# A change to a kernel

A Trainium2 kernel in Tile. Each change is traced through the code before it is run; then its result is given, and at the end why.

## The inputs

From the reference program:

~~~python
D_MODEL = 1024
BATCH = 1
SEQ = 2048
DEPTH = 1
MIX_WIDTH = D_MODEL
RWKV_WIDTH = MIX_WIDTH // 2
RWKV_HEAD_DIM = 64
RWKV_HEADS = RWKV_WIDTH // RWKV_HEAD_DIM
RWKV_DECAY_LORA = 64
RWKV_AAA_LORA = 64
RWKV_GATE_LORA = 128
RWKV_GN_EPS = 64e-5
GLA_WIDTH = MIX_WIDTH - RWKV_WIDTH
GLA_HEADS = 4
GLA_DV = GLA_WIDTH // GLA_HEADS
GLA_DK = GLA_DV // 2
GLA_KEY_WIDTH = GLA_HEADS * GLA_DK
GLA_GATE_LORA = 16
GLA_GATE_TEMP = 16.0
GLA_CHUNK = 64
CONV_WIDTH = 3
PLE_DIM = 256
D_FF = -(-8 * D_MODEL // (3 * 256)) * 256
NORM_EPS = 1e-6
RWKV_SPLITS = (RWKV_WIDTH, 2 * RWKV_WIDTH, 3 * RWKV_WIDTH,
               3 * RWKV_WIDTH + 2 * RWKV_DECAY_LORA,
               3 * RWKV_WIDTH + 2 * RWKV_DECAY_LORA + RWKV_AAA_LORA)
RWKV_IN_WIDTH = RWKV_SPLITS[-1] + RWKV_GATE_LORA
GLA_SPLITS = (2 * GLA_KEY_WIDTH + GLA_WIDTH, 2 * GLA_KEY_WIDTH + 2 * GLA_WIDTH)
GLA_IN_WIDTH = GLA_SPLITS[-1] + 2 * GLA_GATE_LORA
IN_WIDTH = RWKV_IN_WIDTH + GLA_IN_WIDTH
~~~

The reference program's inputs, by name, type and shape:

~~~text
x: float32 [1, 2048, 1024]
p: float32 [1, 1, 2048, 256]
norm_mix_pre: float32 [1, 1024]
norm_mix_post: float32 [1, 1024]
norm_ffn_pre: float32 [1, 1024]
norm_ffn_post: float32 [1, 1024]
norm_ple: float32 [1, 1024]
w_in: float32 [1, 1024, 3424]
rwkv_mu: float32 [1, 1856]
rwkv_w0: float32 [1, 2, 512]
rwkv_w_up: float32 [1, 2, 64, 512]
rwkv_a0: float32 [1, 512]
rwkv_a_up: float32 [1, 64, 512]
rwkv_g_up: float32 [1, 128, 512]
rwkv_k_k: float32 [1, 512]
rwkv_k_a: float32 [1, 512]
rwkv_r_k: float32 [1, 8, 64]
rwkv_ln_w: float32 [1, 512]
rwkv_ln_b: float32 [1, 512]
gla_conv: float32 [1, 3, 1, 1024]
gla_a_up: float32 [1, 2, 16, 256]
gla_a_b: float32 [1, 2, 256]
gla_norm: float32 [1, 128]
w_out: float32 [1, 1024, 1024]
ffn_gate: float32 [1, 1024, 2816]
ffn_up: float32 [1, 1024, 2816]
ffn_down: float32 [1, 2816, 1024]
ple_proj: float32 [1, 256, 1024]
ple_gate: float32 [1, 1024, 1024]
ple_gate_b: float32 [1, 1024]
~~~

## The kernel

This version passes the check below. Parts that the changes do not touch are left out, as marked.

~~~python
from contextlib import ExitStack
import concourse.bass as bass
import concourse.tile as tile
from concourse import mybir
from concourse.masks import make_identity
F32 = mybir.dt.float32
F32R = mybir.dt.float32r
U8 = mybir.dt.uint8
BF16 = mybir.dt.bfloat16
AF = mybir.ActivationFunctionType
ALU = mybir.AluOpType
PSUM = bass.MemoryType.PSUM
DRAM = bass.MemoryType.DRAM
T = 2048
D = 1024
KT = 8
NQ = 4
TQ = 512
XW = TQ + 2
NFT = 27
DFF = 2816
NFF = DFF // 128
KAPPA = 0.6065306597126334
EPS = 1e-6
GN_EPS = 64e-5
FT_W, FT_AL, FT_G = 0, 1, 2
def ft_rkv(i, p):
    return 3 + 4 * i + p
FT_Q, FT_K, FT_V, FT_GG = 15, 17, 19, 23
PV_MU = 0
PV_W0 = 15
PV_A0 = 23
PV_KK = 27
PV_KA = 31
PV_RK = 35
PV_LNW = 39
PV_LNB = 43
PV_CONV = 47
PV_AB = 71
PV_GN = 75
NPV = 76
class K:
    pass
def mm3(nc, out, ah, al, bh, bl, start, stop, **kw):
    nc.tensor.matmul(out, ah, bh, start=start, stop=False, **kw)
    nc.tensor.matmul(out, ah, bl, start=False, stop=False, **kw)
    nc.tensor.matmul(out, al, bh, start=False, stop=stop, **kw)
def setup(ctx, tc, k):
    nc = tc.nc
    c = ctx.enter_context(tc.tile_pool(name="const", bufs=1))
    k.const = c
    k.ident = c.tile([128, 128], F32, name="ident")
    make_identity(nc, k.ident)
    k.pv = c.tile([128, NPV], F32, name="pv")
    nc.sync.dma_start(k.pv, k.a["pv"])
    k.dT = c.tile([128, 4, 2, 32], F32, name="dT")
def col(k, i, n=1):
    return k.pv[:, i:i + n]
def phase_a(ctx, tc, k):
    nc = tc.nc
    V, S, G = nc.vector, nc.scalar, nc.gpsimd
    pool = lambda name, bufs=1, **kw: ctx.enter_context(tc.tile_pool(name=name, bufs=bufs, **kw))
# ... lines 63 to 67 left out
    pp = pool("pa", 1)
# ... lines 69 to 72 left out
    mu1 = c.tile([128, 15], F32, name="mu1")
    V.tensor_scalar(mu1, col(k, PV_MU, 15), -1.0, 1.0, op0=ALU.mult, op1=ALU.add)
    muh = c.tile([128, 15], F32, name="muh")
    V.tensor_scalar(muh, col(k, PV_MU, 15), 0.5, None, op0=ALU.mult)
    w0h = c.tile([128, 8], F32, name="w0h")
    V.tensor_scalar(w0h, col(k, PV_W0, 8), 0.5, None, op0=ALU.mult)
    a0h = c.tile([128, 4], F32, name="a0h")
    V.tensor_scalar(a0h, col(k, PV_A0, 4), -0.5, None, op0=ALU.mult)
    kks = c.tile([128, 4], F32, name="kks")
    V.tensor_scalar(kks, col(k, PV_KK, 4), 0.7071067811865476, None, op0=ALU.mult)
    ka1 = c.tile([128, 4], F32, name="ka1")
    V.tensor_scalar(ka1, col(k, PV_KA, 4), -0.5, 1.0, op0=ALU.mult, op1=ALU.add)
    kah = c.tile([128, 4], F32, name="kah")
    V.tensor_scalar(kah, col(k, PV_KA, 4), -0.5, None, op0=ALU.mult)
    bo = c.tile([128, 128], F32, name="bo")
# ... lines 88 to 90 left out
    m64 = [c.tile([128, TQ], BF16, name=f"m64_{d}") for d in range(2)]
# ... lines 92 to 95 left out
    m128 = c.tile([128, TQ], BF16, name="m128")
    V.memset(m128, 1.0)
    v4 = m128.rearrange("p (c t) -> p c t", t=128)
    V.memset(v4[0:64, :, 0:1], 0.0)
    V.memset(v4[64:128, :, 127:128], 0.0)
    sg16 = c.tile([128, 1], F32, name="sg16")
    V.memset(sg16[0:64], 0.0625)
    V.memset(sg16[64:128], -0.0625)
    nmix = c.tile([128, D], F32, name="nmix")
    nc.sync.dma_start(nmix, a["norm_mix_pre"].to_broadcast([128, D]))
    wup = c.tile([128, 512], F32, name="wup")
    nc.sync.dma_start(wup, a["w_up"])
    aup = c.tile([96, 512], F32, name="aup")
    nc.sync.dma_start(aup, a["a_up"])
    gup = c.tile([128, 512], F32, name="gup")
    nc.sync.dma_start(gup, a["g_up"])
    msk = c.tile([128, 8, 128], U8, name="msk")
    mf = pp.tile([128, TQ], F32, tag="u", bufs=2, name="mf")[:, :128]
    mg = pp.tile([128, TQ], F32, tag="u", bufs=2, name="mg")[:, :128]
    LV = [64, 32, 16, 8, 4, 2, 1]
    V.tensor_copy(msk[:, 7, :], k.ident)
    prev = None
    for li, n in enumerate([128] + LV):
        nb = 128 // n
# ... lines 120 to 122 left out
        G.affine_select(v, v, pattern=[[-n, nb], [0, n]], compare_op=ALU.is_ge, fill=0.0, base=0, channel_multiplier=1)
        G.affine_select(v, v, pattern=[[n, nb], [0, n]], compare_op=ALU.is_gt, fill=0.0, base=n, channel_multiplier=-1)
        if li > 0:
            d = pp.tile([128, TQ], F32, tag="s", bufs=2, name="mdiff")[:, :128]
# ... lines 127 to 129 left out
    kz = [c.tile([128, TQ], F32, name=f"kz{li}") for li in range(7)]
    for li in range(7):
        G.memset(kz[li], 0.0)
    SF = c.tile([64, 4, 128], F32, name="SF")
    V.memset(SF, 0.0)
    def weights(ft):
        wr = wp.tile([128, KT, 128], F32, tag="wr", name="wr")
        nc.sync.dma_start(wr, a["w_in"][ft])
        wh = wp.tile([128, KT, 128], F32R, tag="wh", name="wh")
        S.copy(wh, wr)
        wl = wp.tile([128, KT, 128], F32R, tag="wl", name="wl")
        G.tensor_sub(wl, wr, wh.bitcast(F32))
        return wh, wl
    def make_xn(q):
        t0 = q * TQ
        xh = xp.tile([128, KT, XW], F32R, tag="xh", bufs=k.xbufs, name="xh")
        xl = xp.tile([128, KT, XW], F32R, tag="xl", bufs=k.xbufs, name="xl")
        for i in range(5):
            n = 128 if i < 4 else 2
            xt = xp.tile([128, D], F32, tag="xt", bufs=2, name="xt")
# ... lines 150 to 158 left out
            st = xp.tile([128, 2], F32, tag="st", bufs=4, name="st")
            jk = xp.tile([128, D], BF16, tag="jk", bufs=1, name="jk")
# ... lines 161 to 164 left out
            if i < 4:
                for g in range(2):
                    pt = ps2.tile([128, 512], F32, tag="ps2", name="pt")
# ... lines 168 to 173 left out
            else:
                pt = ps2.tile([128, 512], F32, tag="ps2", name="pt")
# ... lines 176 to 182 left out
    NB = [(0, 258), (258, 256)]
    def zmat(ft, x):
        wh, wl = weights(ft)
        xh, xl = x
        z = zp.tile([128, XW], F32, tag="z", name="z")
        for c0, n in NB:
            pz = ps.tile([128, 512], F32, tag="psz", name="pz")
            for j in range(KT):
                mm3(nc, pz[:, :n], wh[:, j], wl[:, j], xh[:, j, c0:c0 + n], xl[:, j, c0:c0 + n], j == 0, j == KT - 1)
            S.copy(z[:, c0:c0 + n], pz[:, :n])
        return z
    def mixed(z, i, out):
        s = pp.tile([128, TQ], F32, tag="s", bufs=2, name="s")
        G.tensor_add(s, z[:, 0:TQ], z[:, 2:TQ + 2])
        V.tensor_scalar(out, z[:, 1:TQ + 1], mu1[:, i:i + 1], None, op0=ALU.mult)
        V.scalar_tensor_tensor(out, s, muh[:, i:i + 1], out, op0=ALU.mult, op1=ALU.add)
        return out
    def tokmajor(f, dst):
        pt = ps2.tile([128, 512], F32, tag="ps2", name="pt")
        for j in range(4):
            nc.tensor.transpose(pt[:, 128 * j:128 * j + 128], f[:, 128 * j:128 * j + 128], k.ident)
        S.copy(dst, pt)
    def lora(q, x):
        tw = lp.tile([128, TQ], F32, tag="tw", name="tw")
        mixed(zmat(FT_W, x), 0, tw)
        S.activation(tw, tw, AF.Tanh)
        al = lp.tile([128, TQ], F32, tag="al", name="al")
        mixed(zmat(FT_AL, x), 1, al)
        sg = lp.tile([128, TQ], F32, tag="sg", name="sg")
        mixed(zmat(FT_G, x), 2, sg)
        S.activation(sg, sg, AF.Tanh, scale=0.5)
        V.tensor_scalar(sg, sg, 0.5, 0.5, op0=ALU.mult, op1=ALU.add)
        return tw, al, sg
    def rwkv_pair(q, p, x, lo):
# ... lines 217 to 219 left out
        t = lambda tag, bufs=1: pp.tile([128, TQ], F32, tag=tag, bufs=bufs, name=tag)
        cs = slice(p * 128, p * 128 + 128)
# ... lines 222 to 224 left out
        pg = ps2.tile([128, 512], F32, tag="ps2", name="pg")
# ... lines 226 to 236 left out
        pa = ps2.tile([128, 512], F32, tag="ps2", name="pa")
        nc.tensor.matmul(pa, aup[0:64, cs], al[0:64], start=True, stop=True)
        ta = t("ta")
        S.activation(ta, pa, AF.Tanh, bias=a0h[:, p:p + 1], scale=-0.5)
        sq = t("sq")
        S.activation(sq, kr, AF.Square, scale=col(k, PV_KK + p))
        pss = ps2.tile([128, 512], F32, tag="ps2", name="pss")
        nc.tensor.matmul(pss, bo, sq, start=True, stop=True)
        V.tensor_scalar(sq, pss, 1e-24, None, op0=ALU.max)
        S.activation(sq, sq, AF.Ln)
        S.activation(sq, sq, AF.Exp, scale=-0.5)
# ... lines 248 to 258 left out
        V.scalar_tensor_tensor(rk[h0], r[h0], rks[h0], P1[h0], op0=ALU.mult, op1=ALU.mult)
        V.scalar_tensor_tensor(rk[h1], r[h1], rks[h1], P0[h1], op0=ALU.mult, op1=ALU.mult)
        pb = ps2.tile([128, 512], F32, tag="ps2", name="pb")
        nc.tensor.matmul(pb, bo, rk, start=True, stop=True)
        bv = t("out", 2)
# ... lines 264 to 266 left out
        for d in range(2):
            pu = ps2.tile([128, 512], F32, tag="ps2", name="pu")
# ... lines 269 to 276 left out
            E = pp.tile([128, 8, 65], F32, tag="E", bufs=2, name="E")
# ... lines 278 to 282 left out
            st = pp.tile([128, 8, 2, 64], F32, tag="st", bufs=3, name="st")
# ... lines 284 to 286 left out
            st = pp.tile([128, 8, 2, 64], F32, tag="st", bufs=3, name="st")
# ... lines 288 to 290 left out
    def conv(z, i, out, eng):
        t = gp.tile([128, TQ], F32, tag="cv", bufs=1, name="cv")
        w = lambda j: col(k, PV_CONV + 8 * j + i)
        S.activation(t, z[:, 1:TQ + 1], AF.Identity, scale=w(1))
        V.scalar_tensor_tensor(t, z[:, 0:TQ], w(0), t, op0=ALU.mult, op1=ALU.add)
        V.scalar_tensor_tensor(t, z[:, 2:TQ + 2], w(2), t, op0=ALU.mult, op1=ALU.add)
        s = gp.tile([128, TQ], F32, tag="cs", bufs=2, name="cs")
        S.activation(s, t, AF.Tanh, scale=0.5)
        V.scalar_tensor_tensor(out, s, 1.0, t, op0=ALU.add, op1=ALU.mult)
    def gla(q, x, al):
        ts_ = slice(q * TQ, q * TQ + TQ)
        t = lambda tag, bufs=1, n=TQ: gp.tile([128, n], F32, tag=tag, bufs=bufs, name=tag)
        for i in range(2):
            ab = gp.tile([128, 2, TQ], F32, tag="ab", name="ab")
            bx = gp.tile([128, 2, TQ], F32, tag="bx", name="bx")
            for hh in range(2):
                h = 2 * i + hh
                pg = ps2.tile([128, 512], F32, tag="ps2", name="pgl")
# ... lines 309 to 341 left out
    def gla_head(q, h, b, q2, k2, vt):
        t = lambda tag, bufs=1: gp.tile([128, TQ], F32, tag=tag, bufs=bufs, name=tag)
        F_, B_ = slice(0, 64), slice(64, 128)
# ... lines 345 to 347 left out
        S.activation(qh, b, AF.Exp, scale=sg16)
# ... lines 349 to 353 left out
        S.activation(kh, kh, AF.Exp, scale=0.0625)
# ... lines 355 to 357 left out
        kt = t("kt", 1)
        tokmajor(kh, kt)
        sc = t("sc", 2)
        for li in (7, 0, 1, 2, 3, 4, 5, 6):
            pl = ps2.tile([128, 512], F32, tag="ps2", name="pl")
# ... lines 363 to 385 left out
            if li == 7:
                V.tensor_tensor(w4(sc), w4(pl), mk7, op=ALU.mult)
            else:
                V.copy_predicated(w4(sc), mk, w4(pl))
        po = ps2.tile([128, 512], F32, tag="ps2", name="po")
        pi = ps2.tile([128, 512], F32, tag="ps2", name="pi")
        for j in range(4):
            js = slice(128 * j, 128 * j + 128)
            nc.tensor.matmul(pi[:, js], kt[:, js], vt[:, js], start=True, stop=True)
        ib = t("ot", 1)
        S.copy(ib[B_], pi[B_])
        nc.sync.dma_start(k.d["ib"][h, :, 4 * q:4 * q + 4], w4(ib)[B_])
        for j in range(4):
            js = slice(128 * j, 128 * j + 128)
            nc.tensor.matmul(po[:, js], sc[:, js], vt[:, js], start=True, stop=False)
            nc.tensor.matmul(po[:, js], qh[F_, js], SF[:, h, :], start=False, stop=True)
            V.scalar_tensor_tensor(SF[:, h, :], SF[:, h, :], k.dec[F_, h, 4 * q + j:4 * q + j + 1], pi[F_, js], op0=ALU.mult, op1=ALU.add)
        ot = t("ot", 1)
        S.activation(ot, po, AF.Copy, scale=1.0 / 64.0)
        nc.sync.dma_start(k.d["o"][q * TQ:q * TQ + TQ, 128 * h:128 * h + 128].rearrange("(j p) f -> p j f", p=128), w4(ot))
    mk7 = k.ident.unsqueeze(1).to_broadcast([128, 4, 128])
    x = make_xn(0)
    for q in range(NQ):
# ... lines 409 to 420 left out
def phase_b(ctx, tc, k):
    nc = tc.nc
    V, S, G = nc.vector, nc.scalar, nc.gpsimd
    pool = lambda name, bufs=1, **kw: ctx.enter_context(tc.tile_pool(name=name, bufs=bufs, **kw))
    c = pool("cb")
    xp = pool("xb", 8)
    ip = pool("ib", 2)
    np_ = pool("nb", 1)
    sp = pool("sb", 2)
    yp = pool("yb", 1)
    ps = pool("psc", 4, space=PSUM)
    psf = pool("psf", 2, space=PSUM)
    mask = []
    for d in range(2):
        m = c.tile([128, 2, 64], F32, name=f"gm{d}")
        V.memset(m, 1.0)
        sgn = 1 if d == 0 else -1
        for hh in range(2):
            for b, op in ((0, ALU.is_gt), (1, ALU.is_ge)):
                v = m[64 * hh:64 * hh + 64, b, :]
                G.affine_select(v, v, pattern=[[sgn, 64]], compare_op=op, fill=0.0, base=0, channel_multiplier=-sgn)
        mask.append(m)
    i64 = c.tile([128, 64], F32, name="i64")
    V.tensor_copy(i64[0:64], k.ident[0:64, 0:64])
    V.tensor_copy(i64[64:128], k.ident[64:128, 64:128])
    NW = 2
    wpi = []
    for i in range(NW):
        w = c.tile([128, 2, 4, 128], F32, name=f"wpi{i}")
        V.memset(w, 0.0)
        V.tensor_copy(w[64:128, 0, :, 64:128], i64[64:128].unsqueeze(1).to_broadcast([64, 4, 64]))
        V.tensor_copy(w[0:64, 1, :, 0:64], i64[0:64].unsqueeze(1).to_broadcast([64, 4, 64]))
        wpi.append(w)
    ubd = [c.tile([128, 32, 128], F32, name=f"ubd{i}") for i in range(1)]
    for u in ubd:
        G.memset(u, 0.0)
    HR = [slice(0, 64), slice(64, 128)]
    adt = []
    for i in range(2):
        ad = c.tile([128, 8, 2, 64], F32, name=f"ad{i}")
        for h in range(2):
            V.tensor_copy(ad[HR[h], :, h, :], i64[HR[h]].unsqueeze(1).to_broadcast([64, 8, 64]))
        adt.append(ad)
    wi = ai = 0
    rows = lambda h, b: slice(64 * h + 32 * b, 64 * h + 32 * b + 32)
    cA, cJ = (2, 3), (0, 5)
    orders = (range(4), range(3, -1, -1))
    def grams(p, d):
        lst = np_.tile([128, 32, 32], F32, tag="lst", name="lst")
        X = {}
        for gi in orders[d]:
            cs = slice(8 * gi, 8 * gi + 8)
            ar = ip.tile([128, 8, 2, 64], F32, tag="ar", name="ar")
            nc.sync.dma_start(ar, k.d["ar"][p, d, :, cs])
            bk = ip.tile([128, 8, 2, 64], F32, tag="bk", name="bk")
            nc.sync.dma_start(bk, k.d["bk"][p, d, :, cs])
            x = xp.tile([128, 8, 6, 64], F32, tag="x", name="x")
            X[gi] = x
            for c4 in range(2):
                sl = slice(4 * c4, 4 * c4 + 4)
                for h in range(2):
                    pg = ps.tile([128, 4, 2, 64], F32, tag="ps", name="pg")
                    for j in range(4):
                        nc.tensor.matmul(pg[:, j], bk[HR[h], 4 * c4 + j], ar[HR[h], 4 * c4 + j], start=True, stop=True)
                    o = x[:, sl, 2:0:-1, :] if h == 0 else x[:, sl, 3:5, :]
                    V.tensor_tensor(o, pg, mask[d].unsqueeze(1).to_broadcast([128, 4, 2, 64]), op=ALU.mult)
                pt = ps.tile([128, 4, 2, 64], F32, tag="ps", name="pt")
                for j in range(4):
                    nc.tensor.transpose(pt[:, j], bk[:, 4 * c4 + j], k.ident)
                for h in range(2):
                    S.copy(x[:, sl, cJ[h], :], pt[:, :, h, :])
            for h in range(2):
                for b in range(2):
                    S.copy(lst[rows(h, b), cs, :], x[rows(h, b), :, cA[h], 32 * b:32 * b + 32])
        return X, lst
    def inverse(p, d, X, lst):
        f, g = (0, 1) if d == 0 else (1, 0)
        L = np_.tile([128, 32, 32], F32, tag="L", name="L")
        V.transpose(L, lst.rearrange("p c t -> p t c"))
        U = np_.tile([128, 32, 32], F32, tag="U", name="U")
        V.tensor_copy(U, L)
        tmp = np_.tile([128, 256], F32, tag="tmp", name="tmp")
        E = k.sube
        for s in range(1, 31):
            n = 31 - s
            tv = tmp[:, :n * s].rearrange("p (t u) -> p t u", u=s)
            if d == 0:
                lc, ur, uo = L[:, s + 1:32, s:s + 1], U[:, s:s + 1, 0:s], U[:, s + 1:32, 0:s]
            else:
                q = 31 - s
                lc, ur, uo = L[:, 0:q, q:q + 1], U[:, q:q + 1, q + 1:32], U[:, 0:q, q + 1:32]
            E.tensor_tensor(tv, lc.to_broadcast([128, n, s]), ur.to_broadcast([128, n, s]), op=ALU.mult)
            E.tensor_tensor(uo, uo, tv, op=ALU.add)
        V.memset(U.rearrange("p t s -> p (t s)")[:, 0:1024:33], 1.0)
        ub = ubd[0]
        for h in range(2):
            for b in range(2):
                r = rows(h, b)
                V.transpose(ub[r, :, 64 * h + 32 * b:64 * h + 32 * b + 32].rearrange("p c t -> p t c"), U[r])
        for h in range(2):
            G.memset(ub[rows(h, g), :, 64 * h + 32 * f:64 * h + 32 * f + 32], 0.0)
        un = np_.tile([128, 32, 32], F32, tag="L", name="un")
        V.transpose(un.rearrange("p c s -> p s c"), U.rearrange("p t s -> p s t"))
        qs = np_.tile([128, 32, 32], F32, tag="qs", name="qs")
        for half in range(2):
            hs = slice(16 * half, 16 * half + 16)
            pq = ps.tile([128, 16, 32], F32, tag="ps", name="pq")
            for cc in range(16):
                ch = 16 * half + cc
                for h in range(2):
                    nc.tensor.matmul(pq[rows(h, g), cc], X[ch // 8][rows(h, f), ch % 8, cA[h], 32 * g:32 * g + 32], un[rows(h, f), ch], start=True, stop=True)
            for h in range(2):
                S.copy(qs[rows(h, g), hs], pq[rows(h, g)])
            pq = ps.tile([128, 16, 32], F32, tag="ps", name="pq")
            for cc in range(16):
                ch = 16 * half + cc
                for h in range(2):
                    gc = slice(64 * h + 32 * g, 64 * h + 32 * g + 32)
                    nc.tensor.matmul(pq[rows(h, f), cc], qs[rows(h, g), ch], ub[rows(h, g), ch, gc], start=True, stop=True)
            for h in range(2):
                gc = slice(64 * h + 32 * g, 64 * h + 32 * g + 32)
                S.copy(ub[rows(h, f), hs, gc], pq[rows(h, f)])
        return ub
    def vgroup(p, cs):
        sv = sp.tile([128, 2, 8, 64], F32, tag="sv", bufs=3, name="sv")
        nc.sync.dma_start(sv[64:128, 0], k.d["v"][2 * p, :, cs])
        nc.sync.dma_start(sv[0:64, 1], k.d["v"][2 * p + 1, :, cs])
        return sv
    def chain(p, d, X, ub, yacc):
        nonlocal wi, ai
        order = list(orders[d])
        gs = lambda gi: slice(8 * gi, 8 * gi + 8)
        SV = {order[0]: vgroup(p, gs(order[0]))}
        first = 0 if d == 0 else 7
        for h in range(2):
            V.memset(SV[order[0]][HR[h], h, first], 0.0)
        for n, gi in enumerate(order):
            cs = gs(gi)
            x = X[gi]
            if n < 3:
                SV[order[n + 1]] = vgroup(p, gs(order[n + 1]))
            for h in range(2):
                nc.sync.dma_start(x[HR[h], :, cA[h], :], k.d["ar"][p, d, HR[h], cs, 0, :])
            ad = adt[ai % 2]
            ai += 1
            for h in range(2):
                nc.sync.dma_start(ad[HR[h], :, 1 - h, :], k.d["ar"][p, d, HR[h], cs, 1, :])
            pf = [psf.tile([128, 8, 64], F32, tag=f"pf{h}", name="pf") for h in range(2)]
            for c4 in (range(2) if d == 0 else range(1, -1, -1)):
                sl = slice(4 * c4, 4 * c4 + 4)
                pt = ps.tile([128, 4, 128], F32, tag="ps", name="pt1")
                for j in range(4):
                    nc.tensor.transpose(pt[:, j], x[:, 4 * c4 + j, 2:4, :], k.ident)
                t1 = sp.tile([128, 4, 128], F32, tag="t1", name="t1")
                S.copy(t1, pt)
                pw = ps.tile([128, 4, 128], F32, tag="ps", name="pw")
                for j in range(4):
                    nc.tensor.matmul(pw[:, j], ub[:, 8 * gi + 4 * c4 + j], t1[:, j], start=True, stop=True)
                w = wpi[wi % NW]
                wi += 1
                for h in range(2):
                    S.copy(w[HR[h], h], pw[HR[h]])
                H = []
                for h in range(2):
                    ph = ps.tile([128, 4, 128], F32, tag="ps", name="ph")
                    for j in range(4):
                        nc.tensor.matmul(ph[:, j], w[:, h, j], x[:, 4 * c4 + j, 4 * h:4 * h + 2, :], start=True, stop=True)
                    Ht = sp.tile([128, 4, 128], F32, tag=f"H{h}", name="Ht")
                    V.tensor_tensor(Ht[HR[h]], ph[HR[h]], ad[HR[h], sl].rearrange("p c b t -> p c (b t)"), op=ALU.add)
                    S.copy(Ht[HR[1 - h]], ph[HR[1 - h]])
                    H.append(Ht)
                for j in (range(4) if d == 0 else range(3, -1, -1)):
                    ch = 8 * gi + 4 * c4 + j
                    nx = ch + 1 if d == 0 else ch - 1
                    for h in range(2):
                        nc.tensor.matmul(pf[h][:, 4 * c4 + j], H[h][:, j], SV[gi][:, h, ch % 8], start=True, stop=True)
                        if 0 <= nx < 32:
                            dc = k.dT[HR[h], p, d, ch:ch + 1]
                            if h == 0:
                                V.tensor_scalar(SV[nx // 8][HR[h], h, nx % 8], pf[h][HR[h], 4 * c4 + j], dc, None, op0=ALU.mult)
                            else:
                                S.activation(SV[nx // 8][HR[h], h, nx % 8], pf[h][HR[h], 4 * c4 + j], AF.Copy, scale=dc)
            for h in range(2):
                r = HR[1 - h]
                if d == 0:
                    S.copy(yacc[r, cs], pf[h][r])
                else:
                    V.tensor_tensor(yacc[r, cs], yacc[r, cs], pf[h][r], op=ALU.add)
    def groupnorm(yacc, pp, slot):
        st = yp.tile([128, 32, 3], F32, tag="gst", bufs=2, name="gst")
        V.tensor_reduce(st[:, :, 0], yacc, axis=mybir.AxisListType.X, op=ALU.add)
        V.tensor_scalar(st[:, :, 0], st[:, :, 0], 1.0 / 64, None, op0=ALU.mult)
        V.tensor_tensor(yacc, yacc, st[:, :, 0:1].to_broadcast([128, 32, 64]), op=ALU.subtract)
        for gi in range(4):
            cs = slice(8 * gi, 8 * gi + 8)
            sq = yp.tile([128, 8, 64], F32, tag="sq", bufs=1, name="sq")
            S.activation(sq, yacc[:, cs], AF.Square)
            V.tensor_reduce(st[:, cs, 1], sq, axis=mybir.AxisListType.X, op=ALU.add)
        V.tensor_scalar(st[:, :, 1], st[:, :, 1], 1.0 / 64, GN_EPS, op0=ALU.mult, op1=ALU.add)
        G.tensor_tensor(st[:, :, 2], st[:, :, 1], k.mhalf.to_broadcast([128, 32]), op=ALU.pow)
        V.tensor_tensor(yacc, yacc, st[:, :, 2:3].to_broadcast([128, 32, 64]), op=ALU.mult)
        nc.sync.dma_start(k.d["yn"][pp, :, :, slot], yacc)
    def finish(pp):
        for gi in range(8):
            yn = yp.tile([128, 4, 2, 64], F32, tag="yn", bufs=2, name="yn")
            nc.sync.dma_start(yn, k.d["yn"][pp, :, 4 * gi:4 * gi + 4])
            pt = ps.tile([128, 4, 2, 64], F32, tag="ps", name="pty")
            for j in range(4):
                nc.tensor.transpose(pt[:, j], yn[:, j], k.ident)
            c0 = 256 * gi
            for h in range(2):
                kt = 2 * pp + h
                bv = ip.tile([128, 256], F32, tag="bvl", bufs=1, name="bvl")
                gg = ip.tile([128, 256], F32, tag="ggl", bufs=1, name="ggl")
                for u in range(2):
                    hd = 4 * pp + 2 * u + h
                    nc.sync.dma_start(bv[HR[u]], k.d["bv"][64 * hd:64 * hd + 64, c0:c0 + 256])
                    nc.sync.dma_start(gg[HR[u]], k.d["g"][64 * hd:64 * hd + 64, c0:c0 + 256])
                v4 = lambda ap: ap.rearrange("p (j t) -> p j t", t=64)
                V.scalar_tensor_tensor(v4(bv), pt[:, :, 1 - h, :], col(k, PV_LNW + kt), v4(bv), op0=ALU.mult, op1=ALU.add)
                V.scalar_tensor_tensor(bv, bv, col(k, PV_LNB + kt), gg, op0=ALU.add, op1=ALU.mult)
                nc.sync.dma_start(k.d["y"][kt, :, c0:c0 + 256], bv)
    units = [(p, d) for p in range(4) for d in range(2)]
    nxt = grams(*units[0])
    for i, (p, d) in enumerate(units):
        X, lst = nxt
        if d == 0:
            yacc = yp.tile([128, 32, 64], F32, tag="yacc", name="yacc")
        ub = inverse(p, d, X, lst)
        if i + 1 < len(units):
            nxt = grams(*units[i + 1])
        chain(p, d, X, ub, yacc)
        if d == 1:
            groupnorm(yacc, p // 2, p % 2)
            if p % 2 == 1:
                finish(p // 2)
def gla_tail(tc, k):
    nc = tc.nc
    V, S, G = nc.vector, nc.scalar, nc.gpsimd
    tp, ps = k.tail_pools
    B_ = slice(64, 128)
    def head(h):
        s = None
        for q in range(NQ - 1, -1, -1):
            qb = tp.tile([128, 512], F32, tag="qk", bufs=2, name="qb")
            nc.sync.dma_start(qb[B_], k.d["qb"][h, :, q * TQ:q * TQ + TQ])
            ib = tp.tile([128, 4, 128], F32, tag="qq", bufs=2, name="ibl")
            nc.sync.dma_start(ib[B_], k.d["ib"][h, :, 4 * q:4 * q + 4])
            o = tp.tile([128, 4, 128], F32, tag="f", bufs=2, name="ol")
            nc.sync.dma_start(o, k.d["o"][q * TQ:q * TQ + TQ, 128 * h:128 * h + 128].rearrange("(j p) f -> p j f", p=128))
            sg = tp.tile([128, 512], F32, tag="cs", bufs=2, name="sgl")
            nc.sync.dma_start(sg, k.d["sg"][128 * h:128 * h + 128, q * TQ:q * TQ + TQ])
            po = ps.tile([128, 4, 128], F32, tag="ps2", name="po")
            for j in range(3, -1, -1):
                if s is None:
                    s = tp.tile([128, 128], F32, tag="vt", bufs=2, name="sbt")
                    V.memset(s[B_], 0.0)
                nc.tensor.matmul(po[:, j], qb[B_, 128 * j:128 * j + 128], s[B_], start=True, stop=True)
                s2 = tp.tile([128, 128], F32, tag="vt", bufs=2, name="sbt")
                V.scalar_tensor_tensor(s2[B_], s[B_], k.dec[B_, h, 4 * q + j:4 * q + j + 1], ib[B_, j], op0=ALU.mult, op1=ALU.add)
                s = s2
            V.scalar_tensor_tensor(o, po, 1.0 / 64, o, op0=ALU.mult, op1=ALU.add)
            sq = tp.tile([128, 4, 128], F32, tag="cv", bufs=1, name="sqt")
            S.activation(sq, o, AF.Square)
            st = tp.tile([128, 8], F32, tag="stt", bufs=2, name="stt")
            V.tensor_reduce(st[:, 0:4], sq, axis=mybir.AxisListType.X, op=ALU.add)
            V.tensor_scalar(st[:, 0:4], st[:, 0:4], 1.0 / 128, EPS, op0=ALU.mult, op1=ALU.add)
            G.tensor_tensor(st[:, 4:8], st[:, 0:4], k.mhalf.to_broadcast([128, 4]), op=ALU.pow)
            V.tensor_tensor(o, o, st[:, 4:8].unsqueeze(2).to_broadcast([128, 4, 128]), op=ALU.mult)
            pt = ps.tile([128, 4, 128], F32, tag="ps2", name="pto")
            for j in range(4):
                nc.tensor.transpose(pt[:, j], o[:, j], k.ident)
            V.scalar_tensor_tensor(sg, pt.rearrange("p j t -> p (j t)"), k.gnh, sg, op0=ALU.mult, op1=ALU.mult)
            nc.sync.dma_start(k.d["y"][4 + h, :, q * TQ:q * TQ + TQ], sg)
    return head
def split(k, nc, pool, src, shape, tag, raw_tag, bufs=None, raw_bufs=None, lo=None):
    raw = pool.tile(shape, F32, tag=raw_tag, bufs=raw_bufs, name="raw")
    nc.sync.dma_start(raw, src)
    hi = pool.tile(shape, F32R, tag=tag + "h", bufs=bufs, name="whi")
    nc.scalar.copy(hi, raw)
    l = pool.tile(shape, F32R, tag=tag + "l", bufs=bufs, name="wlo")
    (lo or nc.gpsimd).tensor_sub(l, raw, hi.bitcast(F32))
    return hi, l
def rms_scale(k, nc, pool, src, n, tag):
    S, V, G = nc.scalar, nc.vector, nc.gpsimd
    st = pool.tile([128, 4], F32, tag=tag, bufs=4, name="rst")
    jk = pool.tile([128, 1024], BF16, tag="jk", bufs=1, name="jk")
    for i, s in enumerate(src):
        S.activation(jk[:, :s.shape[-1]], s, AF.Square, accum_out=st[:, i:i + 1])
    if len(src) == 2:
        V.tensor_add(st[:, 0:1], st[:, 0:1], st[:, 1:2])
    V.tensor_scalar(st[:, 2:3], st[:, 0:1], 1.0 / n, EPS, op0=ALU.mult, op1=ALU.add)
    G.tensor_tensor(st[:, 3:4], st[:, 2:3], k.mhalf, op=ALU.pow)
    return st[:, 3:4]
def transposed_split(k, nc, ps, src, kts, hi, lo, sl):
    for g in range(0, kts, 4):
        n = min(4, kts - g)
        pt = ps.tile([128, 512], F32, tag="ps", name="ptr")
        for j in range(n):
            nc.tensor.transpose(pt[:, 128 * j:128 * j + 128], src[:, 128 * (g + j):128 * (g + j) + 128], k.ident)
        pv = pt[:, :128 * n].rearrange("p (j t) -> p j t", t=128)
        nc.scalar.copy(hi[:, g:g + n, sl], pv)
        nc.vector.tensor_sub(lo[:, g:g + n, sl], pv, hi[:, g:g + n, sl].bitcast(F32))
def hnorm(k, nc, pool, ps, h, nffn, hh, hl, sl):
    r = rms_scale(k, nc, pool, [h], D, "hst")
    hn = pool.tile([128, D], F32, tag="hn", bufs=1, name="hn")
    nc.vector.scalar_tensor_tensor(hn, h, r, nffn, op0=ALU.mult, op1=ALU.mult)
    transposed_split(k, nc, ps, hn, KT, hh, hl, sl)
TB = 1024
def phase_c(ctx, tc, k):
    nc = tc.nc
    V, S, G = nc.vector, nc.scalar, nc.gpsimd
    a = k.a
    big = ctx.enter_context(tc.tile_pool(name="big", bufs=1))
    cp = ctx.enter_context(tc.tile_pool(name="cc", bufs=1))
    bc = lambda pool, n: (lambda t: (nc.sync.dma_start(t, a[n].to_broadcast([128, D])), t)[1])(pool.tile([128, D], F32, name=n))
    nffn = bc(cp, "norm_ffn_pre")
    def big_pair():
        return [big.tile([128, KT, TB], F32R, tag=t, name=t) for t in ("bh", "bl")]
    hT = big_pair()
    ps = ctx.enter_context(tc.tile_pool(name="psC", bufs=8, space=PSUM))
    with ExitStack() as c2:
        w = c2.enter_context(tc.tile_pool(name="wo", bufs=1))
        p = c2.enter_context(tc.tile_pool(name="c1", bufs=2))
        npost = bc(w, "norm_mix_post")
        woh = w.tile([128, KT, D], F32R, name="woh")
        wol = w.tile([128, KT, D], F32R, name="wol")
        for j in range(KT):
            raw = p.tile([128, D], F32, tag="xr", bufs=2, name="wraw")
# ... lines 750 to 752 left out
        for tb in range(T // 256):
            yr = p.tile([128, KT, 256], F32, tag="yr", bufs=1, name="yr")
            nc.sync.dma_start(yr, k.d["y"][:, :, tb * 256:tb * 256 + 256].rearrange("k p t -> p k t"))
            yh = p.tile([128, KT, 256], F32R, tag="yh", name="yh")
            S.copy(yh, yr)
            yl = p.tile([128, KT, 256], F32R, tag="yl", name="yl")
            V.tensor_sub(yl, yr, yh.bitcast(F32))
            for u in range(2):
                t0 = tb * 256 + u * 128
                us = slice(u * 128, u * 128 + 128)
                pyo = [ps.tile([128, 512], F32, tag="ps", name="pyo") for _ in range(2)]
# ... lines 764 to 767 left out
                h = p.tile([128, D], F32, tag="h", name="h")
                x = p.tile([128, D], F32, tag="xr", name="xr")
# ... lines 770 to 778 left out
    with ExitStack() as c2:
        wp = c2.enter_context(tc.tile_pool(name="wf", bufs=3))
        hp = c2.enter_context(tc.tile_pool(name="hf", bufs=4))
        ap = c2.enter_context(tc.tile_pool(name="af", bufs=1))
        p = c2.enter_context(tc.tile_pool(name="c2", bufs=2))
        npost = bc(ap, "norm_ffn_post")
        nt = TB // 128
        acc = ap.tile([128, nt, D], F32, name="acc")
        GF = 2
        for blk in range(T // TB):
            if blk > 0:
                hT = big_pair()
                for i in range(nt):
                    t0 = blk * TB + 128 * i
                    h = p.tile([128, D], F32, tag="h", bufs=1, name="h")
                    nc.sync.dma_start(h, k.d["h"][t0:t0 + 128])
                    hnorm(k, nc, p, ps, h, nffn, hT[0], hT[1], slice(128 * i, 128 * i + 128))
            for fg in range(NFF // GF):
                hid, wd = [], []
                for f in range(GF * fg, GF * fg + GF):
                    gh, gl = split(k, nc, wp, a["ffn_gate"][f], [128, KT, 128], "w", "wr")
                    uh, ul = split(k, nc, wp, a["ffn_up"][f], [128, KT, 128], "w", "wr")
                    hh = hp.tile([128, TB], F32R, tag="hh", name="hh")
                    hl = hp.tile([128, TB], F32R, tag="hl", name="hl")
                    for b in range(TB // 512):
                        bs = slice(512 * b, 512 * b + 512)
                        pg = ps.tile([128, 512], F32, tag="ps", name="pg")
                        for j in range(KT):
                            mm3(nc, pg, gh[:, j], gl[:, j], hT[0][:, j, bs], hT[1][:, j, bs], j == 0, j == KT - 1)
                        pu = ps.tile([128, 512], F32, tag="ps", name="pu")
                        for j in range(KT):
                            mm3(nc, pu, uh[:, j], ul[:, j], hT[0][:, j, bs], hT[1][:, j, bs], j == 0, j == KT - 1)
                        sl = p.tile([128, 512], F32, tag="sl", name="sl")
# ... lines 812 to 817 left out
                for i in range(nt):
                    is_ = slice(128 * i, 128 * i + 128)
                    for c in range(2):
                        cs = slice(512 * c, 512 * c + 512)
                        pd = ps.tile([128, 512], F32, tag="ps", name="pd")
                        for j in range(GF):
                            mm3(nc, pd, hid[j][0][:, is_], hid[j][1][:, is_], wd[j][0][:, cs], wd[j][1][:, cs], j == 0, j == GF - 1)
                        if fg == 0:
                            S.copy(acc[:, i, cs], pd)
                        else:
                            V.tensor_add(acc[:, i, cs], acc[:, i, cs], pd)
            for i in range(nt):
                t0 = blk * TB + 128 * i
                h = p.tile([128, D], F32, tag="h", bufs=1, name="h")
                nc.sync.dma_start(h, k.d["h"][t0:t0 + 128])
                r = rms_scale(k, nc, p, [acc[:, i]], D, "fst")
                o = p.tile([128, D], F32, tag="hn", bufs=1, name="o")
                V.scalar_tensor_tensor(o, acc[:, i], r, npost, op0=ALU.mult, op1=ALU.mult)
                V.tensor_add(o, o, h)
                nc.sync.dma_start(k.d["h2"][t0:t0 + 128], o)
    with ExitStack() as c2:
        w = c2.enter_context(tc.tile_pool(name="wl", bufs=1))
        p = c2.enter_context(tc.tile_pool(name="c3", bufs=2))
# ... lines 841 to 843 left out
        for j in range(KT):
            raw = p.tile([128, D], F32, tag="wraw", bufs=2, name="wraw")
# ... lines 846 to 848 left out
        wph = w.tile([128, 2, D], F32R, name="wph")
        wpl = w.tile([128, 2, D], F32R, name="wpl")
        for j in range(2):
            raw = p.tile([128, D], F32, tag="wraw", bufs=2, name="wraw")
# ... lines 853 to 855 left out
        for i in range(T // 128):
            t0 = 128 * i
            h = p.tile([128, D], F32, tag="h", bufs=3, name="h")
            nc.sync.dma_start(h, k.d["h2"][t0:t0 + 128])
            pe = p.tile([128, 256], F32, tag="pe", name="pe")
            nc.sync.dma_start(pe, a["p"][t0:t0 + 128])
            hh = p.tile([128, KT, 128], F32R, tag="hh", name="hh")
            hl = p.tile([128, KT, 128], F32R, tag="hl", name="hl")
            transposed_split(k, nc, ps, h, KT, hh, hl, slice(0, 128))
            eh = p.tile([128, 2, 128], F32R, tag="eh", name="eh")
            el = p.tile([128, 2, 128], F32R, tag="el", name="el")
            transposed_split(k, nc, ps, pe, 2, eh, el, slice(0, 128))
            ge = p.tile([128, D], F32, tag="ge", name="ge")
            for c in range(2):
                cs = slice(512 * c, 512 * c + 512)
                pg = ps.tile([128, 512], F32, tag="ps", name="pg")
                for j in range(KT):
                    mm3(nc, pg, hh[:, j], hl[:, j], wgh[:, j, cs], wgl[:, j, cs], j == 0, j == KT - 1)
                pe_ = ps.tile([128, 512], F32, tag="ps", name="pe_")
# ... lines 875 to 883 left out
def consts(tc, k):
    nc = tc.nc
    k.mhalf = k.const.tile([128, 1], F32, name="mhalf")
    nc.vector.memset(k.mhalf, -0.5)
    k.one = k.const.tile([128, 1], F32, name="one")
    nc.vector.memset(k.one, 1.0)
    k.gnh = k.const.tile([128, 1], F32, name="gnh")
    nc.vector.tensor_scalar(k.gnh, col(k, PV_GN), 0.5, None, op0=ALU.mult)
    k.dec = k.const.tile([128, 4, 16], F32, name="dec")
DR = {
    "g": (512, T), "bv": (512, T), "sg": (512, T), "v": (8, 64, 32, 64), "ar": (4, 2, 128, 32, 2, 64), "bk": (4, 2, 128, 32, 2, 64),
    "qb": (4, 64, T), "ib": (4, 64, 16, 128), "o": (T, 512), "y": (8, 128, T), "yn": (2, 128, 32, 2, 64), "h": (T, D), "h2": (T, D),
}
def host_layout(I):
    import numpy as np
    f = lambda n: np.asarray(I[n])[0]
    A = {}
    A["x"] = np.ascontiguousarray(f("x"))
    w = f("w_in")
    cols = [w[:, 1536:1664], np.concatenate([w[:, 1664:1728], w[:, 3392:3424], np.zeros((1024, 32), w.dtype)], 1), w[:, 1728:1856]]
    cols += [w[:, 128 * i:128 * i + 128] for i in range(12)]
    cols += [w[:, 1856 + 128 * i:1984 + 128 * i] for i in range(12)]
    A["w_in"] = np.ascontiguousarray(np.stack([c.reshape(8, 128, 128).transpose(1, 0, 2) for c in cols]))
    z32 = np.zeros(64, w.dtype)
    mu = f("rwkv_mu")
    cp = lambda v: list(v.reshape(-1, 128))
    pv = [mu[1536:1664], np.concatenate([mu[1664:1728], z32]), mu[1728:1856]] + cp(mu[:1536])
    pv += cp(f("rwkv_w0")) + cp(f("rwkv_a0")) + cp(f("rwkv_k_k")) + cp(f("rwkv_k_a")) + cp(f("rwkv_r_k"))
    perm = lambda v: [np.concatenate([v.reshape(8, 64)[i], v.reshape(8, 64)[i + 2]]) for i in (0, 1, 4, 5)]
    pv += perm(f("rwkv_ln_w")) + perm(f("rwkv_ln_b"))
    pv += cp(f("gla_conv"))
    ab = f("gla_a_b").reshape(2, 4, 64)
    pv += [ab[:, h].reshape(128) for h in range(4)]
    pv += [f("gla_norm")]
    A["pv"] = np.ascontiguousarray(np.stack(pv, 1))
    A["norm_mix_pre"] = f("norm_mix_pre").reshape(1, 1024)
    A["w_up"] = np.ascontiguousarray(f("rwkv_w_up").reshape(128, 512))
    ga = f("gla_a_up").reshape(2, 16, 4, 64)
    bd = np.zeros((2, 16, 4, 2, 64), w.dtype)
    bd[0, :, :, 0] = ga[0]
    bd[1, :, :, 1] = ga[1]
    A["a_up"] = np.ascontiguousarray(np.concatenate([f("rwkv_a_up"), bd.reshape(32, 512)], 0))
    A["g_up"] = f("rwkv_g_up")
    wo = f("w_out")
    hd = lambda i: wo[64 * i:64 * i + 64]
    A["w_out"] = np.ascontiguousarray(np.stack([np.concatenate([hd(i), hd(i + 2)]) for i in (0, 1, 4, 5)] + [wo[128 * i:128 * i + 128] for i in range(4, 8)]))
    for n in ("ffn_gate", "ffn_up"):
        A[n] = np.ascontiguousarray(f(n).reshape(8, 128, NFF, 128).transpose(2, 1, 0, 3))
    A["ffn_down"] = f("ffn_down").reshape(NFF, 128, D)
    A["ple_gate"] = f("ple_gate").reshape(8, 128, D)
    A["ple_proj"] = f("ple_proj").reshape(2, 128, D)
    A["p"] = np.ascontiguousarray(np.asarray(I["p"])[0, 0])
    for n in ("norm_mix_post", "norm_ffn_pre", "norm_ffn_post", "norm_ple", "ple_gate_b"):
        A[n] = f(n).reshape(1, D)
    return A
def body(tc, k):
    with ExitStack() as ctx:
        setup(ctx, tc, k)
        consts(tc, k)
        dp = ctx.enter_context(tc.tile_pool(name="dram", bufs=1, space=DRAM))
        k.d = {n: dp.tile(list(s), F32, name="d_" + n) for n, s in DR.items()}
        k.what, k.xbufs, k.sube = "rg", 1, tc.nc.gpsimd
        with ExitStack() as c2:
            phase_a(c2, tc, k)
        with ExitStack() as c2:
            phase_b(c2, tc, k)
        with ExitStack() as c2:
            phase_c(c2, tc, k)
def kernel(**inputs):
    import numpy as np
    import concourse.bacc as _bacc
    from concourse.bass_utils import run_bass_kernel_spmd as _run
    A = host_layout(inputs)
    nc = _bacc.Bacc("TRN2", target_bir_lowering=False, num_devices=1)
    k = K()
    k.a = {n: nc.dram_tensor("in_" + n, v.shape, mybir.dt.from_np(v.dtype), kind="ExternalInput").ap() for n, v in A.items()}
    k.out = nc.dram_tensor("out_0", (T, D), F32, kind="ExternalOutput").ap()
    with tile.TileContext(nc) as tc:
        body(tc, k)
    r = _run(nc, [{"in_" + n: v for n, v in A.items()}], core_ids=[0])
    return np.asarray(r.results[0]["out_0"]).reshape(1, T, D)
~~~

## The check

Each version is built for the chip and then run in the instruction-level simulator with its race detector on. The run must end, and the outputs must be finite and agree with the reference within bounds. A version can fail by a data race, a semaphore race, a deadlock, NaN or inf, wrong values, a read of memory that it has not written, or a refusal by the build. The simulator fills memory that was never written with NaN and refuses most reads of bytes that still belong to an earlier tile. Tile gives a tile its slot at its first write; tiles of one tag take their slots in the order in which the code first writes them, while other ready work may be reordered; a deadlock over slots is found when the kernel is built.

## Change 1, to the kernel above

~~~diff
--- before.py
+++ after.py
@@ -457,9 +457,9 @@
     HR = [slice(0, 64), slice(64, 128)]
     adt = []
     for i in range(2):
-        ad = c.tile([128, 8, 2, 64], F32, name=f"ad{i}")
+        ad = c.tile([128, 4, 2, 64], F32, name=f"ad{i}")
         for h in range(2):
-            V.tensor_copy(ad[HR[h], :, h, :], i64[HR[h]].unsqueeze(1).to_broadcast([64, 8, 64]))
+            V.tensor_copy(ad[HR[h], :, h, :], i64[HR[h]].unsqueeze(1).to_broadcast([64, 4, 64]))
         adt.append(ad)
     wi = ai = 0
     rows = lambda h, b: slice(64 * h + 32 * b, 64 * h + 32 * b + 32)
@@ -494,7 +494,6 @@
                     S.copy(lst[rows(h, b), cs, :], x[rows(h, b), :, cA[h], 32 * b:32 * b + 32])
         return X, lst
     def inverse(p, d, X, lst):
-        f, g = (0, 1) if d == 0 else (1, 0)
         L = np_.tile([128, 32, 32], F32, tag="L", name="L")
         V.transpose(L, lst.rearrange("p c t -> p t c"))
         U = np_.tile([128, 32, 32], F32, tag="U", name="U")
@@ -512,6 +511,9 @@
             E.tensor_tensor(tv, lc.to_broadcast([128, n, s]), ur.to_broadcast([128, n, s]), op=ALU.mult)
             E.tensor_tensor(uo, uo, tv, op=ALU.add)
         V.memset(U.rearrange("p t s -> p (t s)")[:, 0:1024:33], 1.0)
+        return U
+    def inverse2(p, d, X, U):
+        f, g = (0, 1) if d == 0 else (1, 0)
         ub = ubd[0]
         for h in range(2):
             for b in range(2):
@@ -521,7 +523,7 @@
             G.memset(ub[rows(h, g), :, 64 * h + 32 * f:64 * h + 32 * f + 32], 0.0)
         un = np_.tile([128, 32, 32], F32, tag="L", name="un")
         V.transpose(un.rearrange("p c s -> p s c"), U.rearrange("p t s -> p s t"))
-        qs = np_.tile([128, 32, 32], F32, tag="qs", name="qs")
+        qs = np_.tile([128, 32, 32], F32, tag="U", name="qs")
         for half in range(2):
             hs = slice(16 * half, 16 * half + 16)
             pq = ps.tile([128, 16, 32], F32, tag="ps", name="pq")
@@ -561,13 +563,12 @@
                 SV[order[n + 1]] = vgroup(p, gs(order[n + 1]))
             for h in range(2):
                 nc.sync.dma_start(x[HR[h], :, cA[h], :], k.d["ar"][p, d, HR[h], cs, 0, :])
-            ad = adt[ai % 2]
-            ai += 1
-            for h in range(2):
-                nc.sync.dma_start(ad[HR[h], :, 1 - h, :], k.d["ar"][p, d, HR[h], cs, 1, :])
             pf = [psf.tile([128, 8, 64], F32, tag=f"pf{h}", name="pf") for h in range(2)]
             for c4 in (range(2) if d == 0 else range(1, -1, -1)):
-                sl = slice(4 * c4, 4 * c4 + 4)
+                ad = adt[ai % 2]
+                ai += 1
+                for h in range(2):
+                    nc.sync.dma_start(ad[HR[h], :, 1 - h, :], k.d["ar"][p, d, HR[h], 8 * gi + 4 * c4:8 * gi + 4 * c4 + 4, 1, :])
                 pt = ps.tile([128, 4, 128], F32, tag="ps", name="pt1")
                 for j in range(4):
                     nc.tensor.transpose(pt[:, j], x[:, 4 * c4 + j, 2:4, :], k.ident)
@@ -586,7 +587,7 @@
                     for j in range(4):
                         nc.tensor.matmul(ph[:, j], w[:, h, j], x[:, 4 * c4 + j, 4 * h:4 * h + 2, :], start=True, stop=True)
                     Ht = sp.tile([128, 4, 128], F32, tag=f"H{h}", name="Ht")
-                    V.tensor_tensor(Ht[HR[h]], ph[HR[h]], ad[HR[h], sl].rearrange("p c b t -> p c (b t)"), op=ALU.add)
+                    V.tensor_tensor(Ht[HR[h]], ph[HR[h]], ad[HR[h]].rearrange("p c b t -> p c (b t)"), op=ALU.add)
                     S.copy(Ht[HR[1 - h]], ph[HR[1 - h]])
                     H.append(Ht)
                 for j in (range(4) if d == 0 else range(3, -1, -1)):
@@ -606,54 +607,66 @@
                     S.copy(yacc[r, cs], pf[h][r])
                 else:
                     V.tensor_tensor(yacc[r, cs], yacc[r, cs], pf[h][r], op=ALU.add)
-    def groupnorm(yacc, pp, slot):
-        st = yp.tile([128, 32, 3], F32, tag="gst", bufs=2, name="gst")
-        V.tensor_reduce(st[:, :, 0], yacc, axis=mybir.AxisListType.X, op=ALU.add)
+            if d == 1:
+                groupnorm(p, gi, yacc)
+    def groupnorm(p, gi, yacc):
+        cs = slice(8 * gi, 8 * gi + 8)
+        y = yacc[:, cs]
+        st = yp.tile([128, 8, 3], F32, tag="gst", bufs=2, name="gst")
+        V.tensor_reduce(st[:, :, 0], y, axis=mybir.AxisListType.X, op=ALU.add)
         V.tensor_scalar(st[:, :, 0], st[:, :, 0], 1.0 / 64, None, op0=ALU.mult)
-        V.tensor_tensor(yacc, yacc, st[:, :, 0:1].to_broadcast([128, 32, 64]), op=ALU.subtract)
-        for gi in range(4):
-            cs = slice(8 * gi, 8 * gi + 8)
-            sq = yp.tile([128, 8, 64], F32, tag="sq", bufs=1, name="sq")
-            S.activation(sq, yacc[:, cs], AF.Square)
-            V.tensor_reduce(st[:, cs, 1], sq, axis=mybir.AxisListType.X, op=ALU.add)
+        V.tensor_tensor(y, y, st[:, :, 0:1].to_broadcast([128, 8, 64]), op=ALU.subtract)
+        sq = yp.tile([128, 8, 64], F32, tag="sq", bufs=1, name="sq")
+        S.activation(sq, y, AF.Square)
+        V.tensor_reduce(st[:, :, 1], sq, axis=mybir.AxisListType.X, op=ALU.add)
         V.tensor_scalar(st[:, :, 1], st[:, :, 1], 1.0 / 64, GN_EPS, op0=ALU.mult, op1=ALU.add)
-        G.tensor_tensor(st[:, :, 2], st[:, :, 1], k.mhalf.to_broadcast([128, 32]), op=ALU.pow)
-        V.tensor_tensor(yacc, yacc, st[:, :, 2:3].to_broadcast([128, 32, 64]), op=ALU.mult)
-        nc.sync.dma_start(k.d["yn"][pp, :, :, slot], yacc)
-    def finish(pp):
-        for gi in range(8):
-            yn = yp.tile([128, 4, 2, 64], F32, tag="yn", bufs=2, name="yn")
-            nc.sync.dma_start(yn, k.d["yn"][pp, :, 4 * gi:4 * gi + 4])
+        G.tensor_tensor(st[:, :, 2], st[:, :, 1], k.mhalf.to_broadcast([128, 8]), op=ALU.pow)
+        rs = st[:, :, 2:3].to_broadcast([128, 8, 64])
+        if p % 2 == 0:
+            V.tensor_tensor(y, y, rs, op=ALU.mult)
+            nc.sync.dma_start(k.d["yn"][p // 2, :, cs], y)
+            return
+        pp = p // 2
+        yn = yp.tile([128, 8, 2, 64], F32, tag="yn", bufs=1, name="yn")
+        nc.sync.dma_start(yn[:, :, 0], k.d["yn"][pp, :, cs])
+        V.tensor_tensor(yn[:, :, 1], y, rs, op=ALU.mult)
+        c0 = 512 * gi
+        bg = []
+        for h in range(2):
+            bv = ip.tile([128, 512], F32, tag="bvl", name="bvl")
+            gg = ip.tile([128, 512], F32, tag="ggl", name="ggl")
+            for u in range(2):
+                hd = 4 * pp + 2 * u + h
+                nc.sync.dma_start(bv[HR[u]], k.d["bv"][64 * hd:64 * hd + 64, c0:c0 + 512])
+                nc.sync.dma_start(gg[HR[u]], k.d["g"][64 * hd:64 * hd + 64, c0:c0 + 512])
+            bg.append((bv, gg))
+        v4 = lambda ap: ap.rearrange("p (j t) -> p j t", t=64)
+        for b in range(2):
             pt = ps.tile([128, 4, 2, 64], F32, tag="ps", name="pty")
             for j in range(4):
-                nc.tensor.transpose(pt[:, j], yn[:, j], k.ident)
-            c0 = 256 * gi
+                nc.tensor.transpose(pt[:, j], yn[:, 4 * b + j], k.ident)
             for h in range(2):
-                kt = 2 * pp + h
-                bv = ip.tile([128, 256], F32, tag="bvl", bufs=1, name="bvl")
-                gg = ip.tile([128, 256], F32, tag="ggl", bufs=1, name="ggl")
-                for u in range(2):
-                    hd = 4 * pp + 2 * u + h
-                    nc.sync.dma_start(bv[HR[u]], k.d["bv"][64 * hd:64 * hd + 64, c0:c0 + 256])
-                    nc.sync.dma_start(gg[HR[u]], k.d["g"][64 * hd:64 * hd + 64, c0:c0 + 256])
-                v4 = lambda ap: ap.rearrange("p (j t) -> p j t", t=64)
-                V.scalar_tensor_tensor(v4(bv), pt[:, :, 1 - h, :], col(k, PV_LNW + kt), v4(bv), op0=ALU.mult, op1=ALU.add)
-                V.scalar_tensor_tensor(bv, bv, col(k, PV_LNB + kt), gg, op0=ALU.add, op1=ALU.mult)
-                nc.sync.dma_start(k.d["y"][kt, :, c0:c0 + 256], bv)
+                v = v4(bg[h][0][:, 256 * b:256 * b + 256])
+                V.scalar_tensor_tensor(v, pt[:, :, 1 - h, :], col(k, PV_LNW + 2 * pp + h), v, op0=ALU.mult, op1=ALU.add)
+        for h in range(2):
+            bv, gg = bg[h]
+            V.scalar_tensor_tensor(bv, bv, col(k, PV_LNB + 2 * pp + h), gg, op0=ALU.add, op1=ALU.mult)
+            nc.sync.dma_start(k.d["y"][2 * pp + h, :, c0:c0 + 512], bv)
     units = [(p, d) for p in range(4) for d in range(2)]
-    nxt = grams(*units[0])
+    gr = [grams(*units[0]), grams(*units[1])]
+    ub = inverse2(*units[0], gr[0][0], inverse(*units[0], *gr[0]))
     for i, (p, d) in enumerate(units):
-        X, lst = nxt
+        X = gr[i][0]
+        more = i + 1 < len(units)
+        if more:
+            U = inverse(*units[i + 1], *gr[i + 1])
         if d == 0:
             yacc = yp.tile([128, 32, 64], F32, tag="yacc", name="yacc")
-        ub = inverse(p, d, X, lst)
-        if i + 1 < len(units):
-            nxt = grams(*units[i + 1])
         chain(p, d, X, ub, yacc)
-        if d == 1:
-            groupnorm(yacc, p // 2, p % 2)
-            if p % 2 == 1:
-                finish(p // 2)
+        if more:
+            ub = inverse2(*units[i + 1], gr[i + 1][0], U)
+        if i + 2 < len(units):
+            gr.append(grams(*units[i + 2]))
 def gla_tail(tc, k):
     nc = tc.nc
     V, S, G = nc.vector, nc.scalar, nc.gpsimd
@@ -892,7 +905,7 @@
     k.dec = k.const.tile([128, 4, 16], F32, name="dec")
 DR = {
     "g": (512, T), "bv": (512, T), "sg": (512, T), "v": (8, 64, 32, 64), "ar": (4, 2, 128, 32, 2, 64), "bk": (4, 2, 128, 32, 2, 64),
-    "qb": (4, 64, T), "ib": (4, 64, 16, 128), "o": (T, 512), "y": (8, 128, T), "yn": (2, 128, 32, 2, 64), "h": (T, D), "h2": (T, D),
+    "qb": (4, 64, T), "ib": (4, 64, 16, 128), "o": (T, 512), "y": (8, 128, T), "yn": (2, 128, 32, 64), "h": (T, D), "h2": (T, D),
 }
 def host_layout(I):
     import numpy as np
@@ -958,7 +971,7 @@
     k = K()
     k.a = {n: nc.dram_tensor("in_" + n, v.shape, mybir.dt.from_np(v.dtype), kind="ExternalInput").ap() for n, v in A.items()}
     k.out = nc.dram_tensor("out_0", (T, D), F32, kind="ExternalOutput").ap()
-    with tile.TileContext(nc) as tc:
+    with tile.TileContext(nc, schedule_with_timeline_sim=True) as tc:
         body(tc, k)
     r = _run(nc, [{"in_" + n: v for n, v in A.items()}], core_ids=[0])
     return np.asarray(r.results[0]["out_0"]).reshape(1, T, D)
~~~

### Trace

1. Hunks in order.
- (a) `adt` tiles shrink from `[128, 8, 2, 64]` to `[128, 4, 2, 64]`; the identity broadcast becomes `[64, 4, 64]`.
- (b) `inverse` is cut after the diagonal memset and returns `U`. The rest becomes `inverse2(p, d, X, U)`, and the `f, g` line moves there.
- (c) `qs` moves from tag `qs` to tag `U` (pool `nb`, bufs 1).
- (d) In `chain`, `ad` is picked and loaded per `c4`; `sl` goes; the `Ht` add reads all of `ad[HR[h]]`.
- (e) `groupnorm` works on one group of 8 chunks, is called from `chain` when `d == 1`, and absorbs `finish`. `bvl`/`ggl` become `[128, 512]` with the pool's 2 bufs; `yn` becomes `[128, 8, 2, 64]`, bufs 1.
- (f) The driver runs `grams` two units ahead, `inverse` one unit ahead and `inverse2` after `chain`.
- (g) DRAM `yn` becomes `(2, 128, 32, 64)`.
- (h) `TileContext` gets `schedule_with_timeline_sim=True`.

2. (a) and (d): does each `ad` hold the right four chunks? Setup writes the identity at `ad[HR[h], :, h, :]`; the DMA writes `ad[HR[h], :, 1 - h, :]`. Together they cover both halves of dim 2 on both partition halves, so every byte is written before the first add. For d=0, gi=0, c4=0 the source is chunks 0..3; c4=1 gives 4..7; the last trip, gi=3, c4=1, gives 28..31. For d=1 the first is gi=3, c4=1, again 28..31. The source is `[64, 4, 64]`, equal to the destination. The add takes `[64, 4, 128]` on both inputs and the output, with all partitions in `HR[h]`. The old code read `ad[HR[h], sl]`, the same chunks. `sl` has no other reader in `chain`; `grams` defines its own.

3. Reuse of `ad`: `ai` now advances per `c4`, so trip 2 reloads `adt[0]`, read by the adds of trip 0. These are tile accesses, so Tile places the wait for the DMA on both adds. Those adds need `ph`, `w` and `x`, all produced by earlier instructions, so the waiting DMA cannot block its own release.

4. (b): names. What remains of `inverse` uses `d`, `L`, `U`, `tmp`, `E` and not `f` or `g`. `inverse2` sets `f, g` and uses `ubd`, `X`, `U`, `un`, `qs`, `ps`. `inverse(*units[0], *gr[0])` unpacks to p, d, X, lst; `inverse2(*units[0], gr[0][0], ...)` passes p, d, X, U. Both signatures fit.

5. (c): order on tags `L` and `U`, one slot each. First writes go L0, un0, L1, un1 and so on for `L`, and U0, qs0, U1, qs1 for `U`. un0 needs L0 released: the last reads of L0 are in the substitution loop, before `un`. qs0 needs U0 released: the last read of U0 is `V.transpose(un..., U...)`. The first `qs` write copies a `pq` computed from `un`, so it follows that transpose anyway. U1 waits for the last matmul reading qs0, and L1 for the last matmul reading un0; both stand in `inverse2(0)`, ahead of `inverse(1)`. No tile waits on something needing its own successor.

6. (f): is `lst`, one slot, a deadlock? `gr = [grams(*units[0]), grams(*units[1])]` writes lst1 in the code before `inverse(0)` reads lst0. The first `S.copy` into lst1 must wait for `V.transpose(L, lst0...)`, which comes later in the code. That transpose needs lst0's copies, all earlier on ScalarE, and the free first slot of `L`. Nothing in it depends on unit 1. Tile may move ready work ahead, so the transpose can go while the copy is held. On the engines, the ScalarE copy waits for a VectorE instruction that waits only on earlier ScalarE copies: no cycle.

7. Could something held behind that copy stop VectorE? In `grams(1)` the `ps` banks are drained by VectorE and ScalarE into `x`, not through `lst`. `ar` and `bk` are released by matmuls and transposes. Unit 1's four `x` tiles take slots 4..7 of 8. The next `ps` tiles after unit 1 are `pq` of `inverse2(0)`, which come after all the drains. The path to the transpose stays free.

8. Steady state of `x`. At i=0 the loop runs `inverse(1)`, `chain(0)`, `inverse2(1)`, `grams(2)`. `grams(2)` needs four slots; unit 0's tiles were last read in `chain(0)`, earlier in the code. lst2 needs lst1 read, done by `inverse(1)`. At i=3, `inverse(4)` uses `gr[4]`, appended at the end of i=2. At i=6, `i + 2` is 8 and nothing is appended; at i=7 `more` is false. Indices hold on the last trips.

9. Does anyone destroy an `x` plane that `inverse2` still needs? `chain(i)` overwrites `x[HR[h], :, cA[h], :]` by DMA with `ar` data. `inverse2(i)` read that plane, but it precedes `chain(i)`: before the loop for unit 0, at the end of trip i-1 otherwise. `inverse2(1)` after `chain(0)` reads unit 1's own tiles, so the planes stay distinct.

10. `ubd[0]` is single. `chain(0)` reads it through `pw` matmuls; `inverse2(1)` writes it afterwards in the code, so Tile's WAR tracking orders the two. The zeroing of block (g, f) and the writes of the two diagonal blocks and block (f, g) are unchanged when d alternates.

11. (e): are the chunks complete when `groupnorm(p, gi, yacc)` runs? The call stands inside the `gi` loop after both `V.tensor_tensor(yacc[r, cs], ...)` adds, which cover both partition halves. `chain` with d=0 filled all of `yacc` earlier. Mean, square and scale reduce only over the 64 inner values per chunk, so doing 8 chunks at a time gives the same numbers. `st` columns 0, 1, 2 are each written before their read. The `pow` stays on GpSimd with SBUF operands only.

12. `yn`: p=0 writes `k.d["yn"][0, :, cs]` as `[128, 8, 64]`; p=1 reads the same region into `yn[:, :, 0]` and computes `yn[:, :, 1]`. The old slot was `p % 2`, so the order agrees. Units (0,1) and (1,1) each visit gi 3, 2, 1, 0, so every group is written before it is read, under DRAM tile tracking. The yn DRAM shape `(2, 128, 32, 64)` holds it.

13. The tail: `c0 = 512 * gi` equals 8 chunks of 64. For b=1, transposes take `yn[:, 4..7]` into `pt`, and `V.scalar_tensor_tensor` writes columns 256..511 of `bv`. `pt[:, :, 1 - h, :]` is `[128, 4, 64]`, matching `v4`. `bvl` has two slots for the two h tiles held in `bg`, as has `ggl`; the next group waits on the output DMAs and the final product, all earlier. The VectorE instruction has one PSUM input, which the Trainium skill's PSUM page allows; two would be wrong.

14. Space: `bvl` and `ggl` grow by 6 KiB together; `qs` gives back 4 KiB and `ad` 4 KiB; `yn` stays at 4 KiB. SBUF shrinks. PSUM stays at four `ps` and four `pf` banks, and `pty` uses tag `ps`.

15. (h) alters how the schedule is chosen; dependencies and slot rules are the same. Its inner behaviour is not in the code, so no fault is drawn from it.

16. Weighing: no fault was met. The riskiest new access is the write of lst1 before lst0 is read, closed by `V.transpose(L, lst.rearrange("p c t -> p t c"))`, which is ready without unit 1. Next is the reuse of `ubd[0]`, closed by `inverse2` following `chain`. The forecast is a pass, with some doubt left for the slot scheduling under the new option.

Verdict before the run: it passes the check (chance of passing: 85 in 100).

### Result

The version passed the check.

## Why change 1 passed

A near version deadlocked:

~~~text
DeadlockException: Deadlock detected!
Tile bvl_15970 (needed by I-15972, InstDMACopy from kernel.py::638) is waiting for a slot of tag 'bvl' (without tag= or offset=, a tile's tag is its name) of pool 'ib' (bufs=2); all of that tag's slots are held by bvl_15823, bvl_15829.
Tile ggl_15971 (needed by I-15973, InstDMACopy from kernel.py::639) is waiting for a slot of tag 'ggl' (without tag= or offset=, a tile's tag is its name) of pool 'ib' (bufs=2); all of that tag's slots are held by ggl_15824, ggl_15830.
[cut]
~~~

From that version to this one:

~~~diff
--- before.py
+++ after.py
@@ -495,5 +495,4 @@
         return X, lst
     def inverse(p, d, X, lst):
-        f, g = (0, 1) if d == 0 else (1, 0)
         L = np_.tile([128, 32, 32], F32, tag="L", name="L")
         V.transpose(L, lst.rearrange("p c t -> p t c"))
@@ -513,4 +512,7 @@
             E.tensor_tensor(uo, uo, tv, op=ALU.add)
         V.memset(U.rearrange("p t s -> p (t s)")[:, 0:1024:33], 1.0)
+        return U
+    def inverse2(p, d, X, U):
+        f, g = (0, 1) if d == 0 else (1, 0)
         ub = ubd[0]
         for h in range(2):
@@ -522,5 +524,5 @@
         un = np_.tile([128, 32, 32], F32, tag="L", name="un")
         V.transpose(un.rearrange("p c s -> p s c"), U.rearrange("p t s -> p s t"))
-        qs = np_.tile([128, 32, 32], F32, tag="lst", name="qs")
+        qs = np_.tile([128, 32, 32], F32, tag="U", name="qs")
         for half in range(2):
             hs = slice(16 * half, 16 * half + 16)
@@ -653,13 +655,15 @@
     units = [(p, d) for p in range(4) for d in range(2)]
     gr = [grams(*units[0]), grams(*units[1])]
-    ub = inverse(*units[0], *gr[0])
+    ub = inverse2(*units[0], gr[0][0], inverse(*units[0], *gr[0]))
     for i, (p, d) in enumerate(units):
         X = gr[i][0]
-        if i + 1 < len(units):
-            ub2 = inverse(*units[i + 1], *gr[i + 1])
+        more = i + 1 < len(units)
+        if more:
+            U = inverse(*units[i + 1], *gr[i + 1])
         if d == 0:
             yacc = yp.tile([128, 32, 64], F32, tag="yacc", name="yacc")
         chain(p, d, X, ub, yacc)
-        ub = ub2
+        if more:
+            ub = inverse2(*units[i + 1], gr[i + 1][0], U)
         if i + 2 < len(units):
             gr.append(grams(*units[i + 2]))
~~~

The likeliest break is the one-buffer scratch of pool `nb`, where the substitution for the next unit shares slots with the rest of the present one. The line that keeps it right is `qs = np_.tile([128, 32, 32], F32, tag="U", name="qs")`. Slots of a tag go in code order, so qs0 waits only for U0, whose last reader is `V.transpose(un.rearrange(...), U.rearrange(...))`, earlier in the code.

The near version gave `qs` the tag `lst`. Both `grams` calls come first, so the order was lst0, lst1, qs0. lst1 is freed by the transpose into L1. L1 waits for un0 in tag `L`. un0 is still needed by the half 1 `pq`, which in tag `ps` follows the half 0 `pq` that reads qs0. That closes a cycle.

The message names `bvl` and `ggl`, not this cycle. Their DMAs need only phase-A data, so they likely ran ahead and stuck behind stalled work; the rest is cut. The slot rule is the checker's stated rule; the cycle comes from the code.

The near version also ran `inverse(1)` into the single `ubd[0]` before `chain(0)` read it, which would likely give wrong values (not run). Here `inverse2` follows `chain`.

On a chip. No chip run of this version is shown, and a pass in the simulator leaves that open.

The trace in hindsight. The forecast was right. Step 5 decided it: it ordered U0, qs0, U1 and L0, un0, L1 and found that each release stands earlier in the code. Step 6 closed lst1 against lst0, and step 10 closed the single `ubd[0]`. Recounted: `bvl` and `ggl` grow from 2 to 8 KiB together, `qs` and `ad` return 4 KiB each, and PSUM keeps eight banks. Step 16 ranks lst1 before `ubd[0]` and leaves out the `qs` tag, the line that the near version had wrong, although step 5 had closed it. The result settles the doubt left in steps 15 and 16 about the scheduling option for this build.

To carry over. When a pipelining change issues one unit's producer before the previous unit's consumer and a scratch tile shares a one-buffer tag, write out the tag's first writes in code order and check that each earlier tile's last reader needs nothing from the tile that waits.
